# A change to a kernel

A Trainium2 kernel in raw Bass. Each change is traced through the code before it is run; then its result is given, and at the end why.

## The inputs

From the reference program:

~~~python
D_MODEL = 1024
BATCH = 1
SEQ = 256
DEPTH = 2
GMLP_GROUPS = 8
GMLP_GROUP_DIM = 64
GMLP_WIDTH = GMLP_GROUPS * GMLP_GROUP_DIM
CHUNK = 128
MLA_HEADS = 8
QK_NOPE_DIM = 64
QK_ROPE_DIM = 32
V_HEAD_DIM = 64
Q_LORA_RANK = 384
KV_LORA_RANK = 256
QK_HEAD_DIM = QK_NOPE_DIM + QK_ROPE_DIM
MLA_WIDTH = MLA_HEADS * V_HEAD_DIM
ROPE_THETA = 10000.0
Q_BLOCK = 128
IN_SPLITS = (
    GMLP_WIDTH,
    2 * GMLP_WIDTH,
    2 * GMLP_WIDTH + Q_LORA_RANK,
    2 * GMLP_WIDTH + Q_LORA_RANK + KV_LORA_RANK,
    2 * GMLP_WIDTH + Q_LORA_RANK + KV_LORA_RANK + QK_ROPE_DIM,
    2 * GMLP_WIDTH + Q_LORA_RANK + KV_LORA_RANK + QK_ROPE_DIM + D_MODEL,
)
IN_TOTAL = 2 * GMLP_WIDTH + Q_LORA_RANK + KV_LORA_RANK + QK_ROPE_DIM + 2 * D_MODEL
DENSE_FF = 2752
N_EXPERTS = 8
TOP_K = 2
EXPERT_FF = 3584
MOE_BLOCK = 128
N_DENSE = (DEPTH + 1) // 2
N_MOE = DEPTH // 2
EPS = 1e-6
kernel_name = "hybrid_gmlp_mla_moe_block"
_drawn_inputs = setup_inputs
def setup_inputs(seed: int = 0) -> dict:
    key = jax.random.key(seed)
    ks = iter(jax.random.split(key, 32))
    L, D = DEPTH, D_MODEL
    def nrm(shape, scale):
        return jax.random.normal(next(ks), shape, jnp.float32) * scale
    return {
        "x": nrm((BATCH, SEQ, D), 1.0),
        "c": nrm((BATCH, D), 1.0),
        "positions": jnp.broadcast_to(jnp.arange(SEQ, dtype=jnp.int32)[None, :], (BATCH, SEQ)),
        "ada_w": nrm((L, D, 6 * D), D ** -0.5),
        "ada_b": nrm((L, 6 * D), 0.02),
        "norm_mix_pre": 1.0 + nrm((L, D), 0.05),
        "norm_mix_post": 1.0 + nrm((L, D), 0.05),
        "norm_ffn_pre": 1.0 + nrm((L, D), 0.05),
        "norm_ffn_post": 1.0 + nrm((L, D), 0.05),
        "w_in": nrm((L, D, IN_TOTAL), D ** -0.5),
        "gmlp_ln_g": 1.0 + nrm((L, GMLP_WIDTH), 0.05),
        "gmlp_ln_b": nrm((L, GMLP_WIDTH), 0.02),
        "gmlp_ws": nrm((L, GMLP_GROUPS, CHUNK, CHUNK), CHUNK ** -0.5),
        "gmlp_bs": 1.0 + nrm((L, GMLP_GROUPS, CHUNK), 0.02),
        "mla_q_norm": 1.0 + nrm((L, Q_LORA_RANK), 0.05),
        "mla_w_uq": nrm((L, Q_LORA_RANK, MLA_HEADS * QK_HEAD_DIM), Q_LORA_RANK ** -0.5),
        "mla_kv_norm": 1.0 + nrm((L, KV_LORA_RANK), 0.05),
        "mla_w_ukv": nrm((L, KV_LORA_RANK, MLA_HEADS * (QK_NOPE_DIM + V_HEAD_DIM)), KV_LORA_RANK ** -0.5),
        "w_branch_a": nrm((L, GMLP_WIDTH, D), GMLP_WIDTH ** -0.5),
        "w_branch_b": nrm((L, MLA_WIDTH, D), MLA_WIDTH ** -0.5),
        "w_out": nrm((L, D, D), D ** -0.5),
        "ffn_w_gate": nrm((N_DENSE, D, DENSE_FF), D ** -0.5),
        "ffn_w_up": nrm((N_DENSE, D, DENSE_FF), D ** -0.5),
        "ffn_w_down": nrm((N_DENSE, DENSE_FF, D), DENSE_FF ** -0.5),
        "moe_router": nrm((N_MOE, D, N_EXPERTS), D ** -0.5),
        "moe_router_bias": nrm((N_MOE, N_EXPERTS), 0.01),
        "moe_w1": nrm((N_MOE, N_EXPERTS, D, EXPERT_FF), D ** -0.5),
        "moe_w3": nrm((N_MOE, N_EXPERTS, D, EXPERT_FF), D ** -0.5),
        "moe_w2": nrm((N_MOE, N_EXPERTS, EXPERT_FF, D), EXPERT_FF ** -0.5),
    }
def setup_inputs(seed=0):
    import zlib
    import numpy as np
    out = dict(_drawn_inputs(seed))
    spreads = {}
    factors = {'mla_q_norm': 5.888, 'gmlp_ln_b': 2.67}
    for name, (base, spread) in spreads.items():
        noise = np.random.default_rng([zlib.crc32(name.encode()), seed]).standard_normal(out[name].shape)
        drawn = base * np.exp(spread * noise) if base else spread * noise
        out[name] = __import__('jax').numpy.asarray(drawn.astype(out[name].dtype))
    for name, factor in factors.items():
        out[name] = (out[name] * factor).astype(out[name].dtype)
    return out
~~~

## The kernel

This version passes the check below. Parts that the changes do not touch are left out, as marked.

~~~python
import itertools
from contextlib import ExitStack
import numpy as np
import concourse.bass as bass
from concourse import mybir
P = 128
D = 1024
SEQ = 256
T = SEQ // P
K = D // P
L = 2
GROUPS, GDIM = 8, 64
GW = GROUPS * GDIM
HEADS, NOPE, ROPE, VD = 8, 64, 32, 64
QKD = NOPE + ROPE
QR, KVR = 384, 256
QC, KC = QR // P, KVR // P
LATC = QC + KC
HALF = ROPE // 2
THETA = 10000.0
FF_DENSE = 2752
FF_SIZES = (512, 384, 320, 512, 512, 512)
FF_AT = [sum(FF_SIZES[:j]) for j in range(len(FF_SIZES) + 1)]
FF_TILES = [(g, c) for g, w in enumerate(FF_SIZES) for c in range((w + P - 1) // P)]
# ... lines 25 to 29 left out
EXPERTS = 8
FF_EXP = 3584
GRP = 512
NG = FF_EXP // GRP
SPARE = 4
ITEMS = EXPERTS + SPARE
CH = 2048
NRAW, NHIGH = 9, 5
EXTRA = 3
HELD = 5
LEAVE = 320
HIGH_AT, TURNED_AT = NRAW + EXTRA, NRAW + EXTRA + NHIGH
# ... lines 42 to 47 stand in the diff
PLAIN = 8
SETUP = 11 + SPARE + HALF
f32 = mybir.dt.float32
f32r = mybir.dt.float32r
# ... lines 52 to 55 left out
SH_M, SC_M, G_M, SH_F, SC_F, G_F = range(6)
# ... lines 57 to 86 left out
def ffn_chunks():
    out = []
    for j, w in enumerate(FF_SIZES):
        at = FF_SIZES[:j].count(w)
        for kind in ("fg", "fu"):
# ... lines 92 to 94 left out
    return out + [(f"fd{d}", "w_fd", (0, d), CH) for d in FD_OF[NF - 1]]
WEIGHTS = mixer_chunks(0) + ffn_chunks() + mixer_chunks(1)
CHUNK = {name: s for s, (name, _, _, _) in enumerate(WEIGHTS)}
# ... lines 98 to 104 left out
ADA = [(l, v) for l, v, _ in ADA_AT]
def stream():
    out = [("first", 0, k) for k in range(K)]
    for s in range(PLAIN, NW):
        for a, (_, _, at) in enumerate(ADA_AT):
            if s in at:
                out.append(("ada", a, at.index(s)))
        out.append(("w", s, 0))
    return out
STREAM = stream()
RAW_OF = {(kind, n, q): r for r, (kind, n, q) in enumerate(STREAM)}
NR = len(STREAM)
# ... lines 117 to 140 stand in the diff
        c = 6 * (g + 1) + 4 + half
    else:
        c = 6 * g + (0 if kind == "w1" else 2) + half
    return c if c < 4 else c - 2
def item_order():
    out = []
    for g in range(NG):
        out += [(spot(kind, g, h), kind, g, h) for kind in ("w1", "w3") for h in range(2)]
        if g:
            out += [(spot("w2", g - 1, h), "w2", g - 1, h) for h in range(2)]
    return out
LAST = [(PER_ITEM - 2 + h, "w2", NG - 1, h) for h in range(2)]
# ... lines 153 to 155 left out
HALF_CAP = P // 2
TINY_CAP = P // 4
K_TOP = 2
UNITS_ALL = EXPERTS * NG
SMALL_ITEMS = (0,) + tuple(range(LARGE, EXPERTS))
# ... lines 161 to 164 left out
    out, at = [], [0, 0]
# ... lines 166 to 171 left out
UNITS = units()
FIRST = {i: UNITS.index((i, 0)) for i in range(EXPERTS)}
FINAL = {i: UNITS.index((i, NG - 1)) for i in range(EXPERTS)}
END = EXPERTS - 1
SMALL = [i in SMALL_ITEMS for i, _ in UNITS]
TINY = [i == END for i, _ in UNITS]
def slots_of(i):
    return TINY_CAP if i == END else HALF_CAP if i in SMALL_ITEMS else P
N_LARGE = [SMALL[:n].count(False) for n in range(UNITS_ALL + 1)]
N_SMALL = [SMALL[:n].count(True) for n in range(UNITS_ALL + 1)]
PREPS = (0, 1, 5, 2, 6, 3, 7, 4)
PREP_OF = {i: p for p, i in enumerate(PREPS)}
# ... lines 184 to 186 left out
FINISH = sorted((i for i in range(EXPERTS) if i != END), key=FINAL.get)
FINISHED = {i: f + 1 for f, i in enumerate(FINISH)}
# ... lines 189 to 191 left out
for _n in range(UNITS_ALL):
    if _n in FINISH_AT:
        ROWS_OUT[FINISH_AT[_n]] = 16 * (len(ROWS_OUT) + 1)
    if _n == CLEAR_AT:
        ROWS_OUT[END] = 16 * (len(ROWS_OUT) + 1)
ALL_ROWS = max(ROWS_OUT.values())
def same_kind_before(order, i):
# ... lines 199 to 208 stand in the diff
SPLIT_CHUNKS = [c for c in range(ITEMS * PER_ITEM) if c not in PLAIN_CHUNKS]
SPLIT_NO = {c: z for z, c in enumerate(SPLIT_CHUNKS)}
Y_BANK = (3, 5)
X_FIRST = (4, 7, 4, 7)
X_BANK = (1, 3)
CQ_BANK, KR_BANK, V_BANK, U_BANK = (0, 5), (1, 6), (2, 3), (4, 7)
FG_BANK, FU_BANK = (0, 1), (2, 7)
# ... lines 216 to 224 left out
def build(nc, A, out):
    with ExitStack() as ctx:
# ... lines 227 to 233 left out
        raw = sb("raw", [P, NRAW + 1, CH])
# ... lines 235 to 239 left out
        r3 = sb("r3", [P, T * D])
# ... lines 241 to 243 left out
        r6 = sb("r6", [P, 2 * HEADS * SEQ])
        lo_late = nc.alloc_sbuf_tensor_at("lo_late", [P, EXTRA - 1, CH], f32r, offset=r6_at)
        r7 = sb("r7", [P, D])
        gate_m = sb("gate_m", [P, D])
# ... lines 248 to 259 left out
        before = sb("before", [P, P])
# ... lines 261 to 289 left out
        ps = ctx.enter_context(nc.psum_tensor("ps", [P, 8, 512], f32))
# ... lines 291 to 302 left out
        S = r4[:, :].rearrange("p (u s) -> p u s", u=4)
        v_tok = r5[:, :].rearrange("p (t d) -> p t d", t=T)
        qT = r6[0:QKD, 0:HEADS * SEQ].rearrange("p (h s) -> p h s", h=HEADS)
        kT = r6[0:QKD, HEADS * SEQ:2 * HEADS * SEQ].rearrange("p (h s) -> p h s", h=HEADS)
        ln_g, ln_b = r6[:, HEADS * SEQ:HEADS * SEQ + GW], r6[:, HEADS * SEQ + GW:HEADS * SEQ + 2 * GW]
        merged = r6[:, HEADS * SEQ:2 * HEADS * SEQ].rearrange("p (t d) -> p t d", t=T)
        y_exp = r6[:, 0:T * D].rearrange("p (t d) -> p t d", t=T)
        xn = r6[:, T * D:2 * T * D].rearrange("p (t d) -> p t d", t=T)
# ... lines 311 to 316 left out
        early = [r4[:, 320:320 + 2 * (QR + KVR + ROPE)], r3[:, 0:2 * GW], r6[:, 0:1344], r3[:, 1024:1024 + 2 * GW],
                 r6[:, 1344:2688], r5[:, 0:2 * GW], r6[:, 2688:4032], gate_m[:, 0:2 * GW]]
        diag = r4[:, 4 * 512 - T * P:].rearrange("p (t s) -> p t s", t=T)
        slots_i, eidx_i = r4[:, 0:P].bitcast(i32), r4[:, P:P + EXPERTS].bitcast(i32)
        tok_i = r4[:, P + EXPERTS:P + EXPERTS + T].bitcast(i32)
        ang = r4[:, 2 * P:2 * P + T * HALF].rearrange("p (t d) -> p t d", t=T)
        hs = [(r2 if g == NG - 1 else r3)[:, at:at + GRP] for g in range(NG)
              for at in [0 if g == NG - 1 else 1024 + GRP * (g % 2)]]
        h_large = r3[:, 1024:1024 + GRP]
        h_small = r3[:, 1024:1024 + GRP // 2]
        slots_s, slots_t = r4[:, 768:768 + P], r4[:, 896:896 + P]
        y_second = (cbc, gate_m)
        x_staged = r3[:, 0:K * P].rearrange("p (k s) -> p k s", k=K)
        y_rows = {False: r5[:, :], True: gate_m[:, 0:GRP]}
        no_rows = r3[:, 1536:1536 + GRP]
        half_rows_y = rows_y.rearrange("r (q d) -> (r q) d", q=2)
        E = EXPERTS
        def routing_tiles():
# ... lines 335 to 346 left out
            second, ov, orank, ee, one, w3 = tile(1), tile(E), tile(E), tile(E, E), tile(SPARE, E), tile(T, SPARE, E)
# ... lines 348 to 352 left out
            return (ex, sel, lg, rank, wra, wrb, bw, base, cmp, eq, second, ov, orank, ee, one, w3, which, info_f, slot_x, gate_x,
                    over, cnt, order, capx, perm, which_choice, choice_tab)
        def x_pair(i):
            at = slice((i % 2) * P, (i % 2 + 1) * P)
# ... lines 357 to 359 left out
        def hT_small(n):
            return b_whole[0][:, 6:8, 0:P] if n == UNITS_ALL - 1 else b_whole[0][:, 4:6, 0:P]
        def raw_of(r, e=CH):
            slot = RING[r][0]
            if slot == HIDDEN_AT:
                return b_whole[1].rearrange("p k s -> p (k s)")[:, 0:e]
            if slot >= TURNED_AT:
                return hT_raw[slot - TURNED_AT][:, 0:e]
# ... lines 368 to 373 stand in the diff
            slot = RING[r][0]
            return lo[:, slot, 0:e] if slot <= NRAW else lo_late[:, slot - NRAW - 1, 0:e]
        def wait_emptied(engine, r):
            if r >= NR:
                engine.wait_ge(used, NW + r - NR + 1)
            elif STREAM[r][0] == "w":
                engine.wait_ge(used, STREAM[r][1] + 1)
            else:
                engine.wait_ge(raw_done, r + 1)
        def split_at(c):
            return NW + SPLIT_NO[c]
        def split_used(s):
            if s >= NW:
# ... lines 387 to 394 stand in the diff
            return slice(4 * (g % 2), 4 * (g % 2) + 4)
        def ff_rows(j, t):
            at = (j % 2) * 1024 + t * 512
# ... lines 398 to 400 left out
        def col(at, n=1):
# ... lines 402 to 406 left out
        half_in = [sem(f"half_in{k}") for k in range(2)]
        second_in = [sem(f"second_in{s}") for s in range(2)]
        raw_full = [sem(f"raw_full{i}") for i in range(NRAW)] + early_in + half_in + second_in[:1]
# ... lines 410 to 413 left out
        used = sem("used")
# ... lines 415 to 439 left out
        m_gt, m_gtc, m_silu, m_hb, m_t, m_hh, m_h = (sem(n) for n in ("m_gt", "m_gtc", "m_silu", "m_hb", "m_t", "m_hh", "m_h"))
# ... lines 441 to 447 left out
        m_sm = sem("m_sm")
# ... lines 449 to 454 left out
        @block.sync
        def _(sp):
            sp.dma_start(c_row, A["c"]).then_inc(c_in, 16)
# ... lines 458 to 464 stand in the diff
                    sp.wait_ge(x_done, T * (L + 1))
                elif slot == NRAW + 1:
                    sp.wait_ge(o_full, T * L)
                elif slot == NRAW + 2:
                    sp.wait_ge(mt_full, 4 * L)
                elif slot == HIDDEN_AT:
                    sp.wait_ge(used, CHUNK["m1.ab3"] + 1)
                elif slot >= TURNED_AT:
                    sp.wait_ge(used, CHUNK["m1.wo3"] + 1)
                elif slot >= HIGH_AT:
                    sp.wait_ge(used, max(s for s in range(PLAIN, NW) if (s - PLAIN) % NHIGH == slot - HIGH_AT) + 1)
            def early_load(s):
                _, t, (a, b), _ = WEIGHTS[s]
                sp.dma_start(early[s], A[t][a, b]).then_inc(early_in[s], 16)
            def first_pair(kk, arrived):
                for s in range(2):
                    _, t, (a, b), e = WEIGHTS[s]
                    at = slice(kk * e // 2, (kk + 1) * e // 2)
                    sp.dma_start(early[s][:, at], A[t][a, b][:, at]).then_inc(arrived[s], 16)
# ... lines 484 to 491 stand in the diff
                    continue
                if kind == "first":
                    src, e = A["w_first"][q], CH
                elif kind == "ada":
                    l, v = ADA[n]
                    src, e = A["w_ada"][l, v, q], CH
                else:
                    _, t, (a, b), e = WEIGHTS[n]
                    src = A[t][a, b]
                sp.dma_start(raw_of(r, e), src).then_inc(raw_full[RING[r][0]], 16)
# ... lines 502 to 512 stand in the diff
                    i, g = UNITS[n]
                    for half in range(2):
                        moe_load(NR + unit_chunk(n, kind, half), kind, expert[i], g, half)
# ... lines 516 to 529 stand in the diff
                    at = slice(half * 512, (half + 1) * 512)
                    sp.dma_start(out[0, t * P:(t + 1) * P, at], o_sb[:, t, at]).then_inc(out_done, 16)
            sp.wait_ge(route_ready, 1)
            spare = sp.value_load(info[0:1, ITEMS:ITEMS + 1], min_val=0, max_val=SPARE)
            store(0)
            with sp.If(spare > 0):
                for i in range(EXPERTS, ITEMS):
                    with sp.If(spare > i - EXPERTS):
                        item_loads(i, sp.value_load(info[0:1, i:i + 1], min_val=0, max_val=EXPERTS - 1))
                store(1)
                sp.wait_ge(out_done, 128)
            sp.wait_ge(out_done, 64)
        @block.gpsimd
        def _(pool):
            def load_ws(l):
                pool.dma_start(r7[:, :], A["ws"][l]).then_inc(ws_in, 16)
            def load_ln(l):
                pool.dma_start(ln_g, A["ln_g"][l:l + 1].to_broadcast([P, GW])).then_inc(ln_in, 16)
                pool.dma_start(ln_b, A["ln_b"][l:l + 1].to_broadcast([P, GW])).then_inc(ln_in, 16)
            def spread_gate(g, dst, s):
# ... lines 550 to 552 left out
                pool.dma_start(dst[:, :], gate_rows[g:g + 1].rearrange("o p k -> o (p k)").to_broadcast([P, D])).then_inc(s, 16)
# ... lines 554 to 605 left out
            for dst, quarter in ((cosT, 0.25), (sinT, 0.0)):
                r, turn = (rope_t[:, z, 0:T * HALF].rearrange("p (t d) -> p t d", t=T) for z in range(2))
# ... lines 608 to 684 left out
            wait_emptied(pool, LAST_IN[NRAW + 1])
# ... lines 686 to 697 left out
        def _(act):
            done = [PLAIN]
            def hi_part(s):
# ... lines 701 to 705 left out
                act.activation(high_of(s, e), raw_of(r, e), ACT.Copy).then_inc(hi_done, 1)
# ... lines 707 to 712 left out
            def moe_hi(*chunks):
                for c in chunks:
                    if c in SPLIT_NO:
                        r, s = NR + c, split_at(c)
                        wait_full(act, r)
                        act.wait_ge(used, split_used(s - NHIGH))
                        act.activation(high_of(s), raw_of(r), ACT.Copy).then_inc(hi_done, 1)
# ... lines 720 to 735 left out
            def square_half(src, half, acc):
                act.activation(scratch_m[:, half, :], src, ACT.Square, scale=D ** -0.5, accum_out=acc[:, half:half + 1]).then_inc(sq_done, 1)
# ... lines 738 to 787 left out
            for half in range(2):
                act.wait_ge(c_full, half + 1)
                act.activation(cbc[:, half * 512:(half + 1) * 512], ps[:, V_BANK[half], :], ACT.Silu).then_inc(cact_ready, 1)
# ... lines 791 to 912 left out
            def ffn():
# ... lines 914 to 922 left out
                for j, w in enumerate(FF_SIZES):
# ... lines 924 to 928 left out
                    for t in range(T):
                        act.activation(ff_rows(j, t), ps[:, FG_BANK[t], 0:w], ACT.Silu).then_inc(silu_done, 1)
# ... lines 931 to 962 left out
            def rows_scaled(i, h):
# ... lines 964 to 968 left out
                elif small:
                    wait_emptied(act, LAST_IN[HIDDEN_AT])
# ... lines 971 to 978 left out
            def rows_hi(i, h):
                act.wait_ge(m_xf, 2 * PREP_OF[i] + h - 1)
                owner = {3: 1, 4: 2}.get(i)
                if owner is not None:
                    act.wait_ge(used, NW + last_up_chunk(owner) + 1)
                else:
                    act.wait_ge(used, NW + max(LAST_IN[TURNED_AT:]) - NR + 1)
                k = slice(4 * h, 4 * h + 4)
                act.activation(x_pair(i)[0][:, k, :], x_staged[:, k, :], ACT.Copy).then_inc(m_xh, 1)
            def hidden_hi(n):
                act.wait_ge(m_t, n + 1)
                act.activation(bTh[:, 0:4, 0:P], ps[:, 2, :].rearrange("p (c s) -> p c s", c=4), ACT.Copy).then_inc(m_hh, 1)
            def small_silu(n):
                width = GRP * slots_of(UNITS[n][0]) // P
                act.activation(h_small[:, 0:width], ps[:, 0, 0:width], ACT.Silu).then_inc(m_silu, 1)
            def small_turned(n):
                act.wait_ge(m_t, n + 1)
                blocks = 1 if TINY[n] else 2
                act.activation(hT_small(n)[:, 0:blocks, :], ps[:, 2, 0:blocks * P].rearrange("p (c s) -> p c s", c=blocks), ACT.Copy).then_inc(m_h, 1)
            def weighted_y(i):
                small, before_ = i in SMALL_ITEMS, same_kind_before(FINISH, i)
                act.wait_ge(used, NW + unit_chunk(FINAL[i], "w2", 1) + 1)
                if before_ is not None:
                    act.wait_ge(rows_out, ROWS_OUT[before_])
# ... lines 1003 to 1009 left out
            def unit(n):
                i, g = UNITS[n]
                b = max(6 * n - 2, 0)
                if n:
                    moe_hi(b + 2)
                else:
                    moe_hi(3, 4)
                if n in FINISH_AT:
                    weighted_y(FINISH_AT[n])
# ... lines 1019 to 1032 stand in the diff
                if n in TURN_AT:
                    rows_scaled(*TURN_AT[n])
                moe_hi(after if n else 5)
                if n in TURN_AT and TURN_AT[n][0] in LARGE_ITEMS:
                    rows_hi(*TURN_AT[n])
                if n == UNITS_ALL - 1:
                    small_turned(n)
                if n:
                    moe_hi(after + 1)
# ... lines 1042 to 1045 left out
            def spare_hidden_hi(i, g):
                act.wait_ge(m_t, i * NG + g + 1)
                act.activation(bTh[:, hslots(g), 0:P], ps[:, 6, :].rearrange("p (c s) -> p c s", c=4), ACT.Copy).then_inc(m_hh, 1)
            def spare_item(i):
# ... lines 1050 to 1056 left out
                for g in range(NG):
                    c = spot("w1", g)
                    upto_c(min(c + 2, PER_ITEM - 1))
                    act.wait_ge(used, i * PER_ITEM + (NW + c + 1))
                    act.activation(hs[g], ps[:, g % 2, :], ACT.Silu).then_inc(m_silu, 1)
# ... lines 1062 to 1070 left out
            def last_y():
                act.wait_ge(rows_out, ROWS_OUT[LARGE_ITEMS[-1]])
                act.wait_ge(used, NW + EXPERTS * PER_ITEM)
                act.activation(r5[:, 0:D // 4], ps[:, 6, 0:D // 4], ACT.Copy).then_inc(m_yc, 1)
            def drain(i):
                act.wait_ge(m_y0, i - (EXPERTS - 1))
                act.activation(r5[:, 0:512], ps[:, 4, :], ACT.Copy).then_inc(m_yc, 1)
                act.wait_ge(used, i * PER_ITEM + (NW + PER_ITEM))
                act.activation(r5[:, 512:1024], ps[:, 5, :], ACT.Copy).then_inc(m_yc, 1)
            def y_half(q):
                act.activation(scratch[:, q // 2, (q % 2) * 512:(q % 2 + 1) * 512], y_exp[:, q // 2, (q % 2) * 512:(q % 2 + 1) * 512],
                               ACT.Square, scale=D ** -0.5, accum_out=ms[:, q:q + 1]).then_inc(sq_done, 1)
# ... lines 1083 to 1106 left out
        def _(dve):
# ... lines 1108 to 1139 left out
            def first_sum(k, kk, dst):
                r = RAW_OF["first", 0, k]
                if k < 2 and kk == 0:
                    dve.wait_ge(half_in[k], 16)
# ... lines 1144 to 1168 left out
            def lo_part(s):
                r, e = RAW_OF["w", s, 0], WEIGHTS[s][3]
                dve.wait_ge(hi_done, s - PLAIN + 1)
                dve.tensor_tensor(low_of(r, e), raw_of(r, e), high_of(s, e).bitcast(f32), ALU.subtract).then_inc(raw_done, 1)
# ... lines 1173 to 1188 left out
            def moe_lo(*chunks):
                for c in chunks:
                    if c in SPLIT_NO:
                        r, s = NR + c, split_at(c)
                        dve.wait_ge(hi_done, s - PLAIN + 1)
                        dve.tensor_tensor(low_of(r), raw_of(r), high_of(s).bitcast(f32), ALU.subtract).then_inc(raw_done, 1)
# ... lines 1195 to 1221 left out
            def mixed(n, t, last, gate):
                if t:
                    dve.wait_ge(used, CHUNK[last] + 1)
# ... lines 1225 to 1474 left out
            def first_slots(t):
                dve.wait_ge(count_full, t + 1)
                slot = slot_x[:, t, :]
# ... lines 1478 to 1622 left out
            def rows_lo(i, h):
                dve.wait_ge(m_xh, 2 * (i - 1) + h + 1)
                k = slice(4 * h, 4 * h + 4)
# ... lines 1626 to 1631 left out
            def hidden(n):
                dve.wait_ge(m_silu, n + 1)
                dve.wait_ge(used, NW + unit_chunk(n, "w3", 1) + 1)
                dve.tensor_tensor(h_large, h_large, ps[:, 1, :], ALU.mult).then_inc(m_hb, 1)
            def hidden_lo(n):
                dve.wait_ge(m_hh, N_LARGE[n + 1])
                if N_LARGE[n] == 0:
                    wait_emptied(dve, LAST_IN[HIDDEN_AT])
                dve.tensor_tensor(bTl[:, 0:4, 0:P], ps[:, 2, :].rearrange("p (c s) -> p c s", c=4),
                                  bTh[:, 0:4, 0:P].bitcast(f32), ALU.subtract).then_inc(m_h, 1)
            def small_hidden(n):
                dve.wait_ge(m_silu, n + 1)
                dve.wait_ge(used, NW + unit_chunk(n, "w3", 1) + 1)
                width = GRP * slots_of(UNITS[n][0]) // P
                dve.tensor_tensor(h_small[:, 0:width], h_small[:, 0:width], ps[:, 1, 0:width], ALU.mult).then_inc(m_sm, 1)
            def spare_hidden(i, g):
                a = hs[g]
                dve.wait_ge(m_silu, i * NG + g + 1)
                dve.wait_ge(used, i * PER_ITEM + (NW + spot("w3", g) + 1))
                dve.tensor_tensor(a, a, ps[:, 2 + g % 2, :], ALU.mult).then_inc(m_hb, 1)
            def spare_hidden_lo(i, g):
                dve.wait_ge(m_hh, N_LARGE[UNITS_ALL] + (i - EXPERTS) * NG + g + 1)
# ... lines 1654 to 1661 left out
            def add_last(q):
                dve.wait_ge(m_sc, q + 1)
                ya = y_exp[:, q // 2, (q % 2) * 512:(q % 2 + 1) * 512].rearrange("p (c s) -> p c s", c=2)
                dve.tensor_tensor(ya, ya, ps[:, END_BANK[q]:END_BANK[q] + 2, 0:D // 4], ALU.add).then_inc(m_acc, 1)
# ... lines 1666 to 1698 left out
            def unit(n):
                i, g = UNITS[n]
                b = max(6 * n - 2, 0)
                after = b + 6 if n else 4
                if n:
                    moe_lo(b + 2)
# ... lines 1705 to 1719 stand in the diff
                if n in TURN_AT and TURN_AT[n][0] in LARGE_ITEMS:
                    rows_lo(*TURN_AT[n])
                if n in SELECT_AT:
                    select(SELECT_AT[n])
            def spare_item(i):
# ... lines 1725 to 1734 left out
                for g in range(NG):
                    upto_c(spot("w1", g) + 2)
                    if g:
                        spare_hidden_lo(i, g - 1)
                    upto_c(spot("w3", g) + 2)
                    spare_hidden(i, g)
                upto_c(PER_ITEM - 2)
# ... lines 1742 to 1797 left out
        def _(pe):
# ... lines 1799 to 1856 left out
            def token_part(name, l, h, t, first=False):
                width, banks = {"cq": (QR, CQ_BANK), "kr": (KVR + ROPE, KR_BANK), "v": (GW, V_BANK), "u": (GW, U_BANK)}[name]
# ... lines 1859 to 1886 left out
            def mixer(l):
# ... lines 1888 to 1993 left out
                def weigh_v(t):
                    pe.wait_ge(pT_copied, 6 * l + (4, 6)[t])
                    for j in range(HEADS // 2):
                        for kb in range(t + 1):
                            for h in (2 * j, 2 * j + 1):
                                slot, c = (h // 4, h % 4) if t == 0 else ((2 + h // 2) % 4, (h % 2) * 2 + kb)
# ... lines 2000 to 2104 left out
            def ffn():
                def up(kind, j, half, t, first=False):
                    wh, wl = chunk(f"{kind}{j}{'ab'[half]}")
                    bank, width = (FG_BANK if kind == "fg" else FU_BANK)[t], FF_SIZES[j]
# ... lines 2109 to 2116 left out
                def turn(j):
# ... lines 2118 to 2235 left out
            def turn_rows(i, h):
# ... lines 2237 to 2239 left out
                width = slots_of(i)
# ... lines 2241 to 2246 left out
            def moe_part(c):
                pe.wait_ge(raw_done, NR + SPLIT_NO[c] + 1)
                return high_of(split_at(c)), low_of(NR + c)
            def whole_part(c):
                wait_full(pe, NR + c)
# ... lines 2252 to 2259 left out
            def small_up(n, kind):
                i, g = UNITS[n]
                for half in range(2):
# ... lines 2263 to 2265 left out
                    for kk in range(4):
                        k = 4 * half + kk
                        if kind == "w1" and n == 0 and k % 2 == 0:
                            pe.wait_ge(x0_act if k % 4 else x0_dve, half + 1)
                        m = beside(slots_of(i), 0 if kind == "w1" else 1, GRP * slots_of(i) // P, x_small(i)[:, k, :], w, kk * GRP,
                                   k == 0, k == K - 1)
                    m.then_inc(used, 1)
            def unit_up(n, kind):
                i, g = UNITS[n]
                if SMALL[n]:
                    return small_up(n, kind)
                xh, xl = x_pair(i)
                bank = 0 if kind == "w1" else 1
                for half in range(2):
                    if kind == "w1" and g == 0:
                        pe.wait_ge(m_x, 2 * (i - 1) + half + 1)
                    wh, wl = moe_part(unit_chunk(n, kind, half))
                    for kk in range(4):
                        k = 4 * half + kk
                        w = slice(kk * GRP, (kk + 1) * GRP)
                        m = three(ps[:, bank, :], xh[:, k, :], xl[:, k, :], wh[:, w], wl[:, w], k == 0, k == K - 1)
                    m.then_inc(used, 1)
            def unit_turn(n):
                if SMALL[n]:
                    pe.wait_ge(m_sm, N_SMALL[n + 1])
                else:
                    pe.wait_ge(m_hb, N_LARGE[n + 1])
                src = h_small if SMALL[n] else h_large
                for c in range(1 if TINY[n] else 2 if SMALL[n] else 4):
                    m = pe.transpose(ps[:, 2, c * P:(c + 1) * P], src[:, c * P:(c + 1) * P], ident[:, :])
                m.then_inc(m_t, 1)
            def unit_down(n, turn_next=False):
                i, g = UNITS[n]
                small = SMALL[n]
                if g == 0:
                    before_ = same_kind_before(FINISH + [END], i)
                    if before_ is not None:
                        pe.wait_ge(m_yc, FINISHED[before_])
                    elif not small:
                        pe.wait_ge(idx_ready, 3)
                pe.wait_ge(m_h, n + 1)
                if small:
                    for half in range(2):
                        w = whole_part(unit_chunk(n, "w2", half))
                        for cc in range(2):
                            if TINY[n]:
                                at = (2 * half + cc) * TINY_CAP
                                rows, hidden = TINY_CAP, hT_small(n)[:, 0, at:at + TINY_CAP]
                            else:
                                rows, hidden = HALF_CAP, hT_small(n)[:, cc, half * HALF_CAP:(half + 1) * HALF_CAP]
                            m = beside(rows, 6, D * rows // P, hidden, w, cc * D,
                                       g == 0 and half == 0 and cc == 0, g == NG - 1 and half == 1 and cc == 1)
                        m.then_inc(used, 1)
                        if turn_next and half == 0:
                            unit_turn(n + 1)
                    return
                for half in range(2):
                    wh, wl = moe_part(unit_chunk(n, "w2", half))
                    for cc, q in itertools.product(range(2), range(2)):
                        c = 2 * half + cc
                        w = slice(cc * D + q * 512, cc * D + (q + 1) * 512)
                        first, final = g == 0 and c == 0, g == NG - 1 and c == 3
                        m = three(ps[:, 4 + q, :], bTh[:, c, 0:P], bTl[:, c, 0:P], wh[:, w], wl[:, w], first, final)
                    m.then_inc(used, 1)
                    if turn_next and half == 0:
# ... lines 2331 to 2339 stand in the diff
                    slot_rows(0)
                if n in ROWS_AT:
                    slot_rows(ROWS_AT[n])
                if n in TURN_AT:
                    turn_rows(*TURN_AT[n])
                if (i, g) == (END, 3):
                    pe.wait_ge(m_xf, 2 * EXPERTS - 2)
# ... lines 2347 to 2352 stand in the diff
                if n:
                    unit_down(n - 1, turn_next=n == UNITS_ALL - 1)
            def spare_item(i):
                def up(kind, g):
                    for half in range(2):
                        if kind == "w1" and g == 0:
                            pe.wait_ge(m_x, 2 * len(LARGE_ITEMS) + 2 * (i - EXPERTS) + half + 1)
                        wh, wl = part(i, spot(kind, g, half))
                        for kk in range(4):
                            k = 4 * half + kk
                            w = slice(kk * GRP, (kk + 1) * GRP)
                            m = three(ps[:, (0 if kind == "w1" else 2) + g % 2, :], hTh[:, k, 0:P], hTl[:, k, 0:P],
# ... lines 2365 to 2370 left out
                for g in range(NG):
                    up("w1", g)
# ... lines 2373 to 2381 left out
            def spare_turn(i, g):
                pe.wait_ge(m_hb, N_LARGE[UNITS_ALL] + (i - EXPERTS) * NG + g + 1)
# ... lines 2384 to 2386 left out
            def spare_down(i, g, turn_next=False, last=False):
                pe.wait_ge(m_h, i * NG + g + 1)
# ... lines 2389 to 2439 left out
def rows_of(w, kc, tiles=None):
    *lead, k, n = w.shape
    w = w.reshape(*lead, k // (kc * P), kc, P, n)
    return np.ascontiguousarray(np.swapaxes(w, -3, -2)).reshape(*lead, k // (kc * P), P, kc * n)
def cols_of(w, c):
    *lead, k, n = w.shape
    w = np.moveaxis(w.reshape(*lead, k // P, P, n // c, c), -2, -4)
    return np.ascontiguousarray(np.swapaxes(w, -3, -2)).reshape(*lead, n // c, P, k // P * c)
def channels(v):
    return np.moveaxis(v.reshape(*v.shape[:-1], v.shape[-1] // P, P), -1, 0).reshape(P, -1)
def by_partition(v):
    return np.moveaxis(v.reshape(*v.shape[:-1], P, v.shape[-1] // P), -2, 0)
def lay_out(i):
    w_in = i["w_in"]
    u, v, cq, kr, ga, gb = np.split(w_in, np.cumsum([GW, GW, QR, KVR + ROPE, D]), axis=-1)
    ukv = i["mla_w_ukv"].reshape(L, KVR, HEADS, NOPE + VD)
    ukv = np.concatenate([ukv[..., :NOPE].reshape(L, KVR, -1), ukv[..., NOPE:].reshape(L, KVR, -1)], -1)
# ... lines 2457 to 2459 left out
    groups = lambda w, size: np.concatenate([rows_of(w[..., FF_AT[j]:FF_AT[j + 1]], 4) for j in range(NF) if FF_SIZES[j] == size], 0)
    ff = {f"w_{k}{size}": groups(i[name], size) for k, name in (("fg", "ffn_w_gate"), ("fu", "ffn_w_up")) for size in set(FF_SIZES)}
    rows = i["ada_w"].reshape(L, D, 6, D).transpose(0, 2, 3, 1)
    w_ada = rows.reshape(L, 6, 4, 2, P, D).transpose(0, 1, 2, 4, 3, 5).copy()
    w_ada[:, [G_M, G_F]] = rows[:, [G_M, G_F]].reshape(L, 2, P, 4, 2, D).transpose(0, 1, 3, 2, 4, 5)
    ada_b = channels(i["ada_b"]).reshape(P, L, 6, K).copy()
    ada_b[:, :, [G_M, G_F]] = by_partition(i["ada_b"].reshape(L, 6, D)[:, [G_M, G_F]])
    w_first = w_ada[0, [SH_M, SC_M]].transpose(1, 3, 2, 0, 4).reshape(K, P, CH)
# ... lines 2468 to 2474 stand in the diff
        channels(i["mla_q_norm"]), channels(i["mla_kv_norm"]),
        i["gmlp_bs"].transpose(2, 0, 1).reshape(P, -1),
        i["moe_router"][0].reshape(K, P, EXPERTS).transpose(1, 0, 2).reshape(P, -1),
        by_partition(np.stack([i["norm_mix_post"], i["norm_ffn_post"]], 1)).reshape(P, -1),
        np.broadcast_to(i["moe_router_bias"].reshape(1, EXPERTS), (P, EXPERTS)),
        np.ascontiguousarray(i["positions"][0].reshape(T, P).T).view(np.float32)], 1)
    return {
        "x": i["x"], "cols": pack,
        "ln_g": i["gmlp_ln_g"], "ln_b": i["gmlp_ln_b"],
        "ws": i["gmlp_ws"].transpose(0, 3, 1, 2).reshape(L, P, GROUPS * P),
        "w_ada": w_ada, "w_first": w_first, "c": i["c"].reshape(1, D), "w_ck": rows_of(np.concatenate([cq, kr], -1)[:1], 2), "w_vq": rows_of(v[:1], 2),
        "w_cq": rows_of(cq[1:], 4), "w_kr": rows_of(kr[1:], 4), "w_v": rows_of(v[1:], 4), "w_u": rows_of(u, 4),
        "w_uq": cols_of(i["mla_w_uq"], QR), "w_ukv": rows_of(ukv, KC),
        "w_ga": halves(ga), "w_gb": halves(gb),
# ... lines 2489 to 2495 stand in the diff
    from concourse.bass_utils import run_bass_kernel_spmd as _run
    nc = _bacc.Bacc("TRN2", target_bir_lowering=False, num_devices=1, dynamic_dma_scratch_size=8192)
    arrays, args = {}, {}
# ... lines 2499 to 2506 left out
~~~

## The check

Each version is built for the chip and then run in the instruction-level simulator with its race detector on. The run must end, and the outputs must be finite and agree with the reference within bounds. A version can fail by a data race, a semaphore race, a deadlock, NaN or inf, wrong values, a read of memory that it has not written, or a refusal by the build. The simulator fills memory that was never written with NaN and refuses most reads of bytes that still belong to an earlier tile.

## Change 1, to the kernel above

~~~diff
--- before.py
+++ after.py
@@ -42,6 +42,7 @@
 HIDDEN_AT = TURNED_AT + T
 PLACES = HIDDEN_AT + 1
 RETURN = 27
+PAIRED, PAIRED_END = 20, EXPERTS * 6 * NG
 PER_ITEM = 6 * NG
 EPS = 1e-6
 NEG = -1.0e30
@@ -117,24 +118,41 @@
 HIGH_OF = [HIGH_AT + (NW - NHIGH + z - PLAIN) % NHIGH for z in range(NHIGH)]
 JOINS = {-3: NRAW + 1, 6: HIGH_OF[0], 7: HIDDEN_AT, 8: NRAW + 2, 10: HIGH_OF[1], 12: HIGH_OF[2], 14: HIGH_OF[3], 16: HIGH_OF[4],
          17: TURNED_AT, 18: TURNED_AT + 1, 19: NRAW}
+FIRST_PLACES = (1, 6, 3, 8, 4, 0, 7, 2, 5)
+def in_pair(r):
+    return PAIRED <= r - NR < PAIRED_END
 def raw_ring():
-    out, free, fills, last = [], [(0, slot) for slot in range(NRAW)], [0] * PLACES, [None] * PLACES
+    out, free, fills, last = [], [(0, slot) for slot in FIRST_PLACES], [0] * PLACES, [None] * PLACES
+    turn = {slot: k for k, slot in enumerate(FIRST_PLACES)}
+    def may_hold(slot, c):
+        return not ((slot >= HIGH_AT and c >= RETURN) or (HIGH_AT > slot > NRAW and c >= LEAVE)
+                    or (slot == NRAW and c >= EXPERTS * PER_ITEM))
+    def take(r, slot, full):
+        free.append((r + (1 if r < NR and STREAM[r][0] != "w" else HELD), slot))
+        out.append((slot, full, fills[full], last[slot]))
+        last[slot] = r
     for r in range(NR + ITEMS * PER_ITEM):
         c = r - NR
-        if c in JOINS:
-            free.append((-1, JOINS[c]))
-        free.sort()
-        _, slot = free.pop(0)
-        while ((slot >= HIGH_AT and c >= RETURN) or (HIGH_AT > slot > NRAW and c >= LEAVE)
-               or (slot == NRAW and c >= EXPERTS * PER_ITEM)):
+        if in_pair(r) and c % 2:
+            continue
+        for z in range(2 if in_pair(r) else 1):
+            if c + z in JOINS:
+                free.append((-1, JOINS[c + z]))
+        free = sorted((f for f in free if may_hold(f[1], c + in_pair(r))), key=lambda f: (f[0], turn.get(f[1], f[1])))
+        if in_pair(r):
+            when = {slot: k for k, slot in free}
+            at = min((s for s in when if s % 2 == 0 and s + 1 in when), key=lambda s: (max(when[s], when[s + 1]), s))
+            free = [f for f in free if f[1] not in (at, at + 1)]
+            fills[at] += 1
+            take(r, at, at)
+            take(r + 1, at + 1, at)
+        else:
             _, slot = free.pop(0)
-        free.append((r + (1 if r < NR and STREAM[r][0] != "w" else HELD), slot))
-        fills[slot] += 1
-        out.append((slot, fills[slot], last[slot]))
-        last[slot] = r
+            fills[slot] += 1
+            take(r, slot, slot)
     return out
 RING = raw_ring()
-LAST_IN = [max(r for r, (s, _, _) in enumerate(RING) if s == slot) for slot in range(PLACES)]
+LAST_IN = [max(r for r, (s, *_) in enumerate(RING) if s == slot) for slot in range(PLACES)]
 GATES = [(l, v) for l, v in ADA if v in (G_M, G_F)]
 def spot(kind, g, half=1):
     if kind == "w2":
@@ -199,10 +217,24 @@
     j = order.index(i)
     kin = [o for o in order[:j] if (o in SMALL_ITEMS) == (i in SMALL_ITEMS)]
     return kin[-1] if kin else None
+DEFER_FROM = 9
+DEFER = [DEFER_FROM <= n < UNITS_ALL - 1 and SMALL[n] and not SMALL[n - 1] and not SMALL[n + 1] for n in range(UNITS_ALL)]
+AFTER_DEFER = [n > 0 and DEFER[n - 1] for n in range(UNITS_ALL)]
+def product_order():
+    out = []
+    for n in range(UNITS_ALL):
+        if not AFTER_DEFER[n]:
+            out.append((n, "w1"))
+        out.append((n, "w3"))
+        if DEFER[n]:
+            out.append((n + 1, "w1"))
+        if n:
+            out.append((n - 1, "w2"))
+    return out + [(UNITS_ALL - 1, "w2")]
+PRODUCTS = product_order()
+CHUNK_AT = {product: 2 * z for z, product in enumerate(PRODUCTS)}
 def unit_chunk(n, kind, half):
-    if kind == "w2":
-        n += 1
-    return max(6 * n - 2, 0) + {"w1": 0, "w3": 2, "w2": 4 if n < UNITS_ALL else 0}[kind] + half
+    return CHUNK_AT[n, kind] + half
 def last_up_chunk(i):
     return unit_chunk(FINAL[i], "w3", 1)
 PLAIN_CHUNKS = {unit_chunk(n, kind, half) for n in range(UNITS_ALL) if SMALL[n] for kind in ("w1", "w3", "w2") for half in range(2)}
@@ -368,6 +400,9 @@
             if slot >= HIGH_AT:
                 return hi_raw[:, slot - HIGH_AT, 0:e]
             return raw[:, slot, 0:e] if slot <= NRAW else r6[:, (slot - NRAW - 1) * CH:(slot - NRAW - 1) * CH + e]
+        def pair_of(r):
+            slot = RING[r][0]
+            return r6[:, 0:2 * CH] if slot > NRAW else raw[:, slot:slot + 2, :].rearrange("p a n -> p (a n)")
         def high_of(s, e=CH):
             return hi[:, (s - PLAIN) % NHIGH, 0:e]
         def low_of(r, e=CH):
@@ -387,8 +422,8 @@
                 return NW + SPLIT_CHUNKS[s - NW] + 1
             return NW + LAST_IN[HIGH_AT + (s - PLAIN) % NHIGH] - NR + 1
         def wait_full(engine, r):
-            slot, fill, _ = RING[r]
-            engine.wait_ge(raw_full[slot], 16 * (fill + (slot >= NRAW)))
+            _, full, fill, _ = RING[r]
+            engine.wait_ge(raw_full[full], 16 * (fill + (full >= NRAW)))
         def h_at(m):
             return 4 + 8 * (m - 1) if m else 0
         def hslots(g):
@@ -458,7 +493,7 @@
             for t in range(T):
                 sp.dma_start(x[:, t, :], A["x"][0, t * P:(t + 1) * P, :]).then_inc(x_in[t], 16)
             def slot_free(r):
-                slot, fill, before_ = RING[r]
+                slot, _, _, before_ = RING[r]
                 if before_ is not None:
                     wait_emptied(sp, before_)
                 elif slot == NRAW:
@@ -484,8 +519,8 @@
             for r, (kind, n, q) in enumerate(STREAM):
                 slot_free(r)
                 if kind == "first" and q < 2:
-                    sp.dma_start(raw[:, q, 0:D], A["w_first"][q, :, 0:D]).then_inc(half_in[q], 16)
-                    sp.dma_start(raw[:, q, D:CH], A["w_first"][q, :, D:CH]).then_inc(raw_full[q], 16)
+                    sp.dma_start(raw_of(r)[:, 0:D], A["w_first"][q, :, 0:D]).then_inc(half_in[q], 16)
+                    sp.dma_start(raw_of(r)[:, D:CH], A["w_first"][q, :, D:CH]).then_inc(raw_full[RING[r][1]], 16)
                     if q == 0:
                         sp.dma_start(cols[:, :], A["cols"]).then_inc(consts_in, 16)
                     first_pair(q, (early_in, second_in)[q])
@@ -502,11 +537,17 @@
                 if kind == "first":
                     early_load(q)
             def moe_load(r, kind, e, g, half):
+                paired = in_pair(r)
+                if paired and half:
+                    return
+                at = slice(0, 2 * CH) if paired else slice(half * CH, (half + 1) * CH)
                 slot_free(r)
+                if paired:
+                    slot_free(r + 1)
                 src = A["moe_" + kind]
-                src = src[e, g, half] if isinstance(e, int) else \
-                    src[bass.ds(e, 1), g, half, :, :].rearrange("e p n -> p (e n)")
-                sp.dma_start(raw_of(r), src).then_inc(raw_full[RING[r][0]], 16)
+                src = src[e, g, :, at] if isinstance(e, int) else \
+                    src[bass.ds(e, 1), g, :, at].rearrange("e p n -> p (e n)")
+                sp.dma_start(pair_of(r) if paired else raw_of(r), src).then_inc(raw_full[RING[r][1]], 16)
             expert = {0: 0}
             def unit_loads(n, kinds):
                 for kind in kinds:
@@ -516,14 +557,12 @@
             def item_loads(i, e):
                 for c, kind, g, half in item_order() + LAST:
                     moe_load(NR + i * PER_ITEM + c, kind, e, g, half)
-            for n, (i, g) in enumerate(UNITS):
-                if g == 0 and i:
+            for n, kind in PRODUCTS:
+                i, g = UNITS[n]
+                if g == 0 and i and kind == "w1":
                     sp.wait_ge(experts_ready, 1)
                     expert[i] = sp.value_load(info[0:1, i:i + 1], min_val=0, max_val=EXPERTS - 1)
-                unit_loads(n, ("w1", "w3"))
-                if n:
-                    unit_loads(n - 1, ("w2",))
-            unit_loads(UNITS_ALL - 1, ("w2",))
+                unit_loads(n, (kind,))
             def store(n):
                 for i, (t, half) in enumerate(((1, 0), (1, 1), (0, 0), (0, 1))):
                     sp.wait_ge(o_done, 4 * n + i + 1)
@@ -1019,14 +1058,18 @@
                 if n:
                     moe_hi(b + 3)
                     moe_hi(b + 4)
-                    (small_turned if SMALL[n - 1] else hidden_hi)(n - 1)
-                    moe_hi(b + 5)
+                    if not DEFER[n]:
+                        (small_turned if SMALL[n - 1] else hidden_hi)(n - 1)
+                        moe_hi(b + 5)
                 after = b + 6 if n else 4
                 up_done(n, "w1")
                 if SMALL[n]:
                     small_silu(n)
                 else:
                     act.activation(h_large, ps[:, 0, :], ACT.Silu).then_inc(m_silu, 1)
+                if DEFER[n]:
+                    moe_hi(b + 5)
+                    hidden_hi(n - 1)
                 if (i, g) == (END, 3):
                     act.wait_ge(m_gt, 1)
                     act.activation(r4[:, 512:512 + SEQ], ps[:, 3, 0:SEQ], ACT.Copy).then_inc(m_gtc, 1)
@@ -1705,15 +1748,19 @@
                 moe_lo(b + 3)
                 if n:
                     moe_lo(b + 4)
-                    if not SMALL[n - 1]:
+                    if not SMALL[n - 1] and not DEFER[n]:
                         hidden_lo(n - 1)
                     moe_lo(b + 5)
+                if DEFER[n]:
+                    small_hidden(n)
+                    hidden_lo(n - 1)
                 if n == 1:
                     rows(0)
                 if n in ROWS_AT:
                     rows(ROWS_AT[n])
                 moe_lo(after)
-                (small_hidden if SMALL[n] else hidden)(n)
+                if not DEFER[n]:
+                    (small_hidden if SMALL[n] else hidden)(n)
                 moe_lo(after + 1)
                 if n in TABLES:
                     TABLES[n]()
@@ -2331,9 +2378,15 @@
                         unit_turn(n + 1)
             def unit(n):
                 i, g = UNITS[n]
-                if n:
+                if n and not AFTER_DEFER[n]:
                     pe.wait_ge(m_silu, n)
-                unit_up(n, "w1")
+                if AFTER_DEFER[n]:
+                    unit_down(n - 2)
+                else:
+                    unit_up(n, "w1")
+                if DEFER[n]:
+                    pe.wait_ge(m_hb, N_LARGE[n])
+                    unit_up(n, "w3")
                 if n:
                     unit_turn(n - 1)
                 if n == 1:
@@ -2347,6 +2400,10 @@
                     for t in range(T):
                         m = pe.transpose(ps[:, 3, t * P:(t + 1) * P], r4[:, 256 + t * P:256 + (t + 1) * P], ident[:, :])
                     m.then_inc(m_gt, 1)
+                if DEFER[n]:
+                    pe.wait_ge(m_silu, n + 1)
+                    unit_up(n + 1, "w1")
+                    return
                 unit_up(n, "w3")
                 if n == 1:
                     pe.wait_ge(ov_ready, 1)
@@ -2468,7 +2525,7 @@
     w_ada = np.ascontiguousarray(w_ada).reshape(L, 6, 4, P, CH)
     halves = lambda w: np.concatenate([rows_of(w[..., q * 512:(q + 1) * 512], 4) for q in range(2)], 1)
     up = lambda w: np.ascontiguousarray(
-        w[0].reshape(EXPERTS, 2, 4, P, NG, GRP).transpose(0, 4, 1, 3, 2, 5)).reshape(EXPERTS, NG, 2, P, CH)
+        w[0].reshape(EXPERTS, 2, 4, P, NG, GRP).transpose(0, 4, 3, 1, 2, 5)).reshape(EXPERTS, NG, P, 2 * CH)
     pack = np.concatenate([
         channels(i["c"]), ada_b.reshape(P, -1),
         channels(np.stack([i["norm_mix_pre"], i["norm_ffn_pre"]], 1)),
@@ -2489,7 +2546,7 @@
         "w_ab": np.stack([rows_of(i[f"w_branch_{b}"][..., q * 512:(q + 1) * 512], 4)[:, 0] for q in range(2) for b in "ab"], 1), "w_o": rows_of(i["w_out"], 2),
         "w_fd": rows_of(fd, 2), **ff,
         "moe_w1": up(i["moe_w1"]), "moe_w3": up(i["moe_w3"]),
-        "moe_w2": rows_of(i["moe_w2"][0], 2).reshape(EXPERTS, NG, 2, P, CH),
+        "moe_w2": rows_of(i["moe_w2"][0], 4).reshape(EXPERTS, NG, P, 2 * CH),
     }
 def kernel(**inputs):
     import concourse.bacc as _bacc
~~~

### Trace

1. Hunks in order.
- Constants `PAIRED, PAIRED_END`: chunks 20 to 335 load two at a time.
- `raw_ring`: slot order `FIRST_PLACES`, `may_hold`, `take`, paired slots. RING entries become 4-tuples. `LAST_IN` is adapted.
- `DEFER`, `AFTER_DEFER`, `PRODUCTS`, `CHUNK_AT`, `unit_chunk`: new product order.
- `pair_of`: a view of `raw` or `r6`. `wait_full` and `slot_free` unpack four fields.
- First loads: `raw_of(r)` and `raw_full[RING[r][1]]`.
- `moe_load`: one DMA of 2*CH columns per pair. The SP loop walks `PRODUCTS`.
- ACT `unit`: in a deferred unit, `hidden_hi(n - 1)` and `moe_hi(b+5)` move after `small_silu(n)`.
- DVE `unit`: `small_hidden(n)` then `hidden_lo(n - 1)`, after `moe_lo(b+5)`.
- PE `unit`: in a deferred unit, w3(n) runs before `unit_turn(n-1)`, then w1(n+1); w2(n-1) moves to the next unit.
- Host: `up` and `moe_w2` become [E, NG, P, 2*CH].

2. Host layout. `transpose(0, 4, 3, 1, 2, 5)` on (E, 2, 4, P, NG, GRP) gives (E, NG, P, 2, 4, GRP), so columns 0 to 2047 are half 0 and 2048 to 4095 are half 1. An unpaired load takes `slice(half * CH, (half + 1) * CH)`, the same data as before. For w2, `rows_of(.., 4)` gives four 1024-column rows per partition, and half 0 holds rows 0 and 1. This agrees with `w = slice(cc * D + ...)`.

3. Pair addressing. `raw` has NRAW + 1 = 10 places, so `raw[:, 8:10]` is in bounds, and places 10 and 11 are `r6[:, 0:4096]`. Could places 12 and up be chosen as a pair, which `pair_of` would send to `r6`? From c = 26, `may_hold` is asked about 27 and removes them. At c = 20, 22 and 24 the choice is the pair with the smallest later free time. The high places join at c = 6, 10, 12, 14, 16 and are taken at once, so any high pair was last taken at c = 10 or later. Six takes at c = 0..5 come from the older ordinary places, and `FIRST_PLACES` appears arranged so that they make three pairs. The exact alignment depends on NR, whose lines are left out. Nothing printed shows a wrong choice.

4. Fill counts. A pair bumps `fills[at]` once and both entries carry `full = at`. One DMA adds 16 to `raw_full[at]`, and `wait_full` waits on that semaphore. Both halves' slots are passed through `slot_free` before the DMA. The count agrees. A pair at (8, 9) counts on semaphore 8; a single in 9 counts on 9 with its extra 16.

5. Chunk order against PE order. Take a deferred n with b = 6n - 2. `PRODUCTS` gives (n,w1) b, (n,w3) b+2, (n+1,w1) b+4, (n-1,w2) b+6, (n+1,w3) b+8, (n,w2) b+10. PE runs w1(n), w3(n), turn(n-1), w1(n+1); then in unit n+1 `unit_down(n - 2)` with that unit's n, which is the old n-1, then turn(n), w3(n+1), down(n). The `used` increments follow the chunk numbers. For n = 9: w1 52, w3 54, w1(10) 56, w2(8) 58, w3(10) 60, w2(9) 62.

6. PSUM banks. Bank 1: w3(n) would overwrite w3(n-1) while `hidden(n-1)` reads it, but `pe.wait_ge(m_hb, N_LARGE[n])` covers it, since N_LARGE[n] counts n-1. Bank 0: w1(n+1) follows `pe.wait_ge(m_silu, n + 1)`. Bank 2: turn(n) follows `unit_down(n-1)`, whose `pe.wait_ge(m_h, n)` form waits for `hidden_lo(n-1)`. Bank 1 again: w3(n+1) follows turn(n), which waited `m_sm`.

7. Could the order deadlock? Chunks b+4 and b+5 are needed by w1(n+1). ACT does `moe_hi(b + 4)` before the silu and `moe_hi(b+5)` after it; the silu needs only w1(n). DVE does both low parts before `small_hidden(n)`, which needs w3(n), issued without those chunks. Turn(n-1) precedes w1(n+1), so `hidden_hi(n-1)` can proceed. If n-2 is large, the high slot for b+5 was last used by b-4, which PE has passed. No cycle appears.

8. SBUF operand of the silu. The definitions are
`h_large = r3[:, 1024:1024 + GRP]` (columns 1024 to 1535) and
`h_small = r3[:, 1024:1024 + GRP // 2]` (columns 1024 to 1279).
They share bytes, and the diff leaves both alone. In a deferred unit n, which is small with n-1 large, what keeps `small_silu(n)` from writing columns 1024.. while n-1's hidden rows are still needed there?
Before: `hidden_hi(n-1)` ran first on ACT, and its `act.wait_ge(m_t, n)` meant PE had finished transposing `h_large`.
After: with `DEFER[n]` that call is skipped before `up_done(n, "w1")` and made only after `small_silu(n)`. The removed order took the `m_t` wait with it.

9. Is there another ordering? `up_done` is left out; its name and arguments concern the w1 product. PE's w1(n) comes before w3(n) and `unit_turn(n-1)`, so completion of w1(n) says nothing about the transpose. The turn reads `src = h_large` after waiting `m_hb` only. PE waits for `m_silu` n+1 only after the turn. DVE's `hidden(n-1)` also reads and writes `h_large`. PE waits for its `m_hb` only after w1(n), so ACT's silu is unordered with that multiply too. The preceding `moe_hi` waits on fills and `used`, neither of which is an `m_t` or `m_hb` wait.
So `small_silu(n)` writes columns 1024 to 1279 (or to 1151 for the tiny item) while PE's transpose reads 1024 to 1535, with no edge either way. In time the silu would usually land first, during w3(n), so the first transposed blocks of the large expert would also be wrong.

10. Is `DEFER` ever true? It needs n from 9 to 54, small with large neighbours. `units` is partly left out, but `PREPS = (0, 1, 5, 2, 6, 3, 7, 4)` alternates small and large experts, and `at = [0, 0]` merges two lists. After item 0 there are 28 large and 21 small units if large items are 1 to 4. A small unit between two large ones is to be expected, and `hidden_hi(n - 1)` in the deferred branch presumes it.

11. DVE side. `small_hidden(n)` multiplies in place in `h_small` and waits `used` for w3(n), which is before turn(n-1) on PE. That is a second write into the transpose's source with no `m_t` wait ahead of it; `hidden_lo(n-1)` with its `m_hh` wait comes later. The same aliasing is exposed twice.

12. Weighing. The paired loads, layouts, product order and PSUM guards hold in the printed lines, with the ring's alignment unseen. The deferred unit loses the wait that protected the shared `r3` columns from ACT's silu, at every such unit. The race detector should meet it before any comparison of outputs; wrong values are the consequence behind it. The forecast is a data race between ACT's silu and the DVE multiply or PE transpose of `h_large`.

Verdict before the run: it fails with a data race (chance of passing: 9 in 100).

### Result

The version failed with a data race.

~~~text
RaceCondition: Single-core race (core 0)
WRITE(r3) without proper synchronization with prior op READ(r3) which is PE instruction #2946, but this WRITE is only synchronized with PE instructions through #2929.
Prior Instruction I-10304 :  PE Matmult wait:S[m_hb]>=2 out=[dt.float32@ps_set+1024:[[4096, 128], [1, 128]]] in=[dt.float32@ident_set:[[128, 128], [1, 128]], dt.float32@r3_set+1024:[[2048, 128], [1, 128]]] start_tensor_calc=True stop_tensor_calc=True is_transpose=True tile_size=(128, 128) tile_position=(0, 0) 
Current Instruction I-2803 : ACT Activation wait:S[used]>=145 out=[dt.float32@r3_set+1024:[[2048, 128], [1, 256]]] in=[dt.float32@ps_set:[[4096, 128], [1, 256]], 0, 1, 0] func=ActivationFunctionType.Silu  update:S[m_silu]++1
~~~

## Trying a fix

Steps 8 and 9 found this. PE's transpose, waiting `m_hb>=2`, still reads r3 at 1024; ACT's Silu, waiting only `used>=145`, writes 256 columns there, covered through PE #2929 rather than #2946. The silu needs `m_t` at n, which also protects step 11's multiply through `m_silu`.

~~~diff
--- before.py
+++ after.py
@@ -1065,4 +1065,6 @@
                 up_done(n, "w1")
                 if SMALL[n]:
+                    if DEFER[n]:
+                        act.wait_ge(m_t, n)
                     small_silu(n)
                 else:
~~~

`m_t` at n follows the last transpose of unit n-1, and PE reaches it before waiting for `m_silu` at n + 1, so no cycle shows. The large multiply precedes that transpose through `m_hb`, and `small_hidden` follows the silu. The product order and paired loads stay. The remaining risk is a second fault hidden by the first, in the left-out ring alignment, row timing or the moved down products. Chance of passing: 83 in 100.

The patched version passed the check.

The run confirms that the `m_t` wait removes the race without a deadlock and that no second fault shows; the patched version was not run on a chip. It cures the fault: the silu, and `small_hidden(n)` behind it, now follow the transpose. Given up is the silu's overlap with w3(n) and `unit_turn(n-1)` in deferred units. The later `hidden_hi(n-1)`, the product order and the paired loads stay. Separate bytes for `h_small` and `h_large` would also remove this conflict, but whether `r3` or another buffer has room rests on left-out lines.

## Why change 1 failed

A write to bytes that another engine reads needs an ordering path from that read; the message applies this rule. Before the change the protection was `act.wait_ge(m_t, n + 1)` inside `hidden_hi`, called with n - 1 ahead of `small_silu(n)`. A chip could compute wrong values in the same way (not run): the Trainium skill's architecture overview says engines run in parallel and unsynchronized access to the same memory is a real hazard.

The trace in hindsight. The forecast was right. Step 8 decided it, by asking which wait left together with the moved `hidden_hi(n-1)`. One remark in step 9 is not borne out by the report: "In time the silu would usually land first". The message lists the PE transpose as the prior operation and the silu as the current one; the trace's order was a guess. The chunk numbers 52 to 62, the range 9 to 54 and the 256-column overlap recount correctly. Steps 3 and 10 rested on left-out lines (NR, `units`); the failure settles that a deferred unit occurs, and the patched version, with its ring and product order untouched, supports steps 3 to 7. Step 11's second write, by `small_hidden(n)`, was not reported; it waits for `m_silu`, so the patched version orders it as well. Step 9's unordered DVE multiply was not reported either; it is now ordered through `m_hb` and `m_t`.

To carry over. When a call is moved later on an engine, list the semaphore wait inside it and check each instruction it used to precede, especially one that writes a buffer aliased with what another engine still reads.
